# A change to a kernel

A Trainium2 kernel in Tile. Each change is traced through the code before it is run; then its result is given, and at the end why.

## The inputs

From the reference program:

~~~python
D_MODEL = 1024
BATCH = 1
SEQ = 1024
DEPTH = 1
DEC_BATCH = 8
DEC_SEQ = 8
PAST_LEN = 1024
PAGE_SIZE = 128
D_CONV = D_MODEL // 4
D_ATTN = D_MODEL - D_CONV
HEAD_DIM = 64
N_HEADS = D_ATTN // HEAD_DIM
D_IN = 2 * D_CONV + 3 * D_ATTN
CONV_A_WIDTH = 31
DILATED_GROUPS = ((128, 1), (512, 4), (2048, 16))
MAX_WINDOW = 2048
BAND_BLOCK = 128
D_FF = ((8 * D_MODEL // 3 + 255) // 256) * 256
FFN_CONV_WIDTH = 3
EPS = 1e-6
NEG_INF = -1e30
SCALE = HEAD_DIM ** -0.5
kernel_name = 'hymba_conformer_dilated_convffn_step'
_drawn_inputs = setup_inputs
def setup_inputs(seed: int = 0) -> dict:
    key = jax.random.key(seed)
    ks = jax.random.split(key, 24)
    f32 = jnp.float32
    def nrm(k, shape, scale):
        return jax.random.normal(k, shape, f32) * scale
    win = min(MAX_WINDOW, PAST_LEN)
    return {
        'x_prompt': nrm(ks[0], (BATCH, SEQ, D_MODEL), 1.0),
        'x_sample': nrm(ks[1], (DEC_BATCH, DEC_SEQ, D_MODEL), 1.0),
        'cache_k_win': nrm(ks[2], (DEPTH, DEC_BATCH, win, N_HEADS, HEAD_DIM), 1.0),
        'cache_v_win': nrm(ks[3], (DEPTH, DEC_BATCH, win, N_HEADS, HEAD_DIM), 1.0),
        'state_conv_a': nrm(ks[4], (DEPTH, DEC_BATCH, CONV_A_WIDTH - 1, D_CONV), 0.5),
        'state_conv_ffn': nrm(ks[5], (DEPTH, DEC_BATCH, FFN_CONV_WIDTH - 1, D_FF), 1.0),
        'norm_mix_g': 1.0 + nrm(ks[6], (DEPTH, D_MODEL), 0.1),
        'w_in': nrm(ks[7], (DEPTH, D_MODEL, D_IN), D_MODEL ** -0.5),
        'conv_a_w': nrm(ks[8], (DEPTH, CONV_A_WIDTH, D_CONV), CONV_A_WIDTH ** -0.5),
        'conv_a_b': nrm(ks[9], (DEPTH, D_CONV), 0.02),
        'ln_a_g': 1.0 + nrm(ks[10], (DEPTH, D_CONV), 0.1),
        'ln_a_b': nrm(ks[11], (DEPTH, D_CONV), 0.02),
        'w_out': nrm(ks[12], (DEPTH, D_CONV + D_ATTN, D_MODEL), (D_CONV + D_ATTN) ** -0.5),
        'norm_ffn_g': 1.0 + nrm(ks[13], (DEPTH, D_MODEL), 0.1),
        'w_ffn_gate': nrm(ks[14], (DEPTH, D_MODEL, D_FF), D_MODEL ** -0.5),
        'w_ffn_up': nrm(ks[15], (DEPTH, D_MODEL, D_FF), D_MODEL ** -0.5),
        'ffn_conv_w': nrm(ks[16], (DEPTH, FFN_CONV_WIDTH, D_FF), FFN_CONV_WIDTH ** -0.5),
        'ffn_conv_b': nrm(ks[17], (DEPTH, D_FF), 0.02),
        'w_ffn_down': nrm(ks[18], (DEPTH, D_FF, D_MODEL), D_FF ** -0.5),
        'norm_final_g': 1.0 + nrm(ks[19], (D_MODEL,), 0.1),
    }
def setup_inputs(seed=0):
    import zlib
    import numpy as np
    out = dict(_drawn_inputs(seed))
    spreads = {}
    factors = {'conv_a_b': 4.304, 'ln_a_b': 8.0, 'ffn_conv_b': 5.623}
    for name, (base, spread) in spreads.items():
        noise = np.random.default_rng([zlib.crc32(name.encode()), seed]).standard_normal(out[name].shape)
        drawn = base * np.exp(spread * noise) if base else spread * noise
        out[name] = __import__('jax').numpy.asarray(drawn.astype(out[name].dtype))
    for name, factor in factors.items():
        out[name] = (out[name] * factor).astype(out[name].dtype)
    return out
~~~

## The kernel

This version passes the check below. Parts that the changes do not touch are left out, as marked.

~~~python
from contextlib import ExitStack, contextmanager
import numpy as np
import concourse.bass as bass
import concourse.bacc as bacc
import concourse.tile as tile
from concourse import mybir
from concourse.bass_utils import run_bass_kernel_spmd
from concourse.masks import make_identity
F32 = mybir.dt.float32
F32R = mybir.dt.float32r
AF = mybir.ActivationFunctionType
ALU = mybir.AluOpType
PSUM = bass.MemoryType.PSUM
P = 128
D = 1024
S = 1024
B = 8
T = 8
NS = B * T
N = S + NS
KT = D // P
DC = 256
NP = 6
DFF = 2816
NF = DFF // P
CW = 31
NCACHE = 768
NKEY = NCACHE + NS
EPS = 1e-6
BIG = 1e30
LN2 = float(np.log(2.0))
CHUNKS = ((0, 384), (384, 384), (768, 320))
QSPLIT = (3, 3, 3, 3, 3, 3, 2, 2)
TAIL = ((0, 384), (384, 384), (768, 320))
CH = 384
NCH = NCACHE // CH
TB, WB, ZA, ZF, GA = 6, 6, 4, 11, 2
KB, QB, YB, HB, UB, PT = 5, 1, 7, 5, 2, 3
SBUFS = {"S": (3, 3, 2), "U": (3, 3, 1)}
NS1, PN = 4, 4
HEADS = (0, 6)
PARTS = (3, 3, 2)
PUMP, GB = 5, 1
GW = 2 + S + B * (T + 2)
SAMPLE_POS = [p for p in range(512) if p % 16 < 8] + list(range(512, 1024))
C_GMIX, C_GFFN, C_GFIN = 0, 8, 16
C_AW, C_AB, C_LG, C_LB = 24, 24 + 62, 24 + 64, 24 + 66
C_FW, C_FB = 92, 92 + 66
NPAR = C_FB + 22
def trunk_kernel(tc, xT, w_in, w_out, w_gate, w_up, w_down, par, kc, vc, sa, sf, pmask, smask,
                 yT, kT, vT, ca, cas, cf):
    nc = tc.nc
    with (
        tc.tile_pool(name="const", bufs=1) as cp,
        tc.tile_pool(name="big", bufs=TB) as tp,
        tc.tile_pool(name="w", bufs=WB) as wp,
        tc.tile_pool(name="small", bufs=4) as sp,
        tc.tile_pool(name="spill", bufs=1, space=bass.MemoryType.DRAM) as dp,
    ):
        cnt = [0]
        def nm(s):
            cnt[0] += 1
            return f"{s}_{cnt[0]}"
        zone = {}
        @contextmanager
        def zones(name, right=False):
            kw = dict(side=("right" if right else "left"), reuse_waits="tile")
            with (tc.tile_pool(name="sb" + name, bufs=1, **kw) as zone[name],
                  tc.tile_pool(name="ps" + name, bufs=1, space=PSUM, **kw) as zone[name + "ps"]):
                yield
        main = [None, 0]
        @contextmanager
        def main_zone(name, nz):
            with zones(name):
                main[:] = [name, nz]
                yield
        def bank(z, tag, bufs):
            return zone[z + "ps"].tile([P, 512], F32, tag=tag, name=nm(tag), bufs=bufs)
        def zt(z, tag, bufs, s, w=N, dt=F32):
            return zone[z].tile([P, w], dt, tag=tag, name=nm(s), bufs=bufs)
        def keep(s, w=N):
            return tp.tile([P, w], F32, tag="T", name=nm(s))
        def zbig(s, dt=F32, w=N):
            return zt(main[0], "Z", main[1], s, w, dt)
        ident = cp.tile([P, P], F32, name="ident")
        make_identity(nc, ident)
        prm = cp.tile([P, NPAR], F32, name="prm")
        nc.sync.dma_start(prm, par)
        ones = cp.tile([P, P], F32, name="ones")
        nc.vector.memset(ones, 1.0)
        onesc = cp.tile([P, P], F32, name="onesc")
        nc.vector.memset(onesc, 1.0 / DC)
        def col(c):
            return prm[:, c:c + 1]
        def load_w(src, nk, lo_eng):
            w = nk * P
            raw = wp.tile([P, w], F32, tag="W", name=nm("wr"))
            nc.sync.dma_start(raw if len(src.shape) == 2 else raw.rearrange("p (m c) -> p m c", m=src.shape[1]), src)
            hi = wp.tile([P, w], F32R, tag="W", name=nm("wh"))
            nc.scalar.activation(hi, raw, AF.Copy)
            lo = wp.tile([P, w], F32R, tag="W", name=nm("wl"))
            lo_eng.tensor_sub(lo, raw, hi.bitcast(F32))
            return hi.rearrange("p (k c) -> p k c", c=P), lo.rearrange("p (k c) -> p k c", c=P)
        def load_cache(Z, src):
            t = zt(Z, "C", SBUFS[Z][0], "cr", 4 * CH)
            nc.sync.dma_start(t, src)
            return t.rearrange("p (j s) -> p j s", j=4)
        def gemm(w, x, nk, evac, chunks=CHUNKS):
            whi, wlo = w
            for (t0, n) in chunks:
                ps = bank(*gbank[0])
                for k in range(nk):
                    xh, xl = x[k]
                    nc.tensor.matmul(ps[:, :n], whi[:, k, :], xh[:, t0:t0 + n], start=(k == 0), stop=False)
                    nc.tensor.matmul(ps[:, :n], whi[:, k, :], xl[:, t0:t0 + n], start=False, stop=False)
                    nc.tensor.matmul(ps[:, :n], wlo[:, k, :], xh[:, t0:t0 + n], start=False, stop=(k == nk - 1))
                evac(ps, t0, n)
        gbank = [("S", "g", 4)]
        rbank = [("S", "ss", 2)]
        def rstd(sq, div, new, width=N):
            ps = bank(*rbank[0])
            nt = -(-width // P)
            size = [min(P, width - i * P) for i in range(nt)]
            for i, n in enumerate(size):
                nc.tensor.matmul(ps[:n, i:i + 1], sq[:, i * P:i * P + n], ones[:, 0:1], start=True, stop=True)
            v = sp.tile([P, 9], F32, tag="rv", name=nm("rv"), bufs=2)[:, :nt]
            nc.vector.memset(v, 1.0)
            nf = width // P
            nc.vector.tensor_scalar(v[:, 0:nf], ps[:, 0:nf], 1.0 / div, EPS, op0=ALU.mult, op1=ALU.add)
            if nf < nt:
                n = size[-1]
                nc.vector.tensor_scalar(v[:n, nf:nt], ps[:n, nf:nt], 1.0 / div, EPS, op0=ALU.mult, op1=ALU.add)
            r = sp.tile([P, 9], F32, tag="rr", name=nm("rr"), bufs=2)[:, :nt]
            nc.vector.reciprocal(r, v)
            nc.scalar.activation(r, r, AF.Sqrt)
            t = sp.tile([P, 9], F32, tag="rt", name=nm("rt"), bufs=2)[:, :nt]
            nc.vector.tensor_mul(t, r, r)
            nc.vector.scalar_tensor_tensor(t, t, -0.5, v, op0=ALU.mult, op1=ALU.mult)
            nc.vector.scalar_tensor_tensor(r, t, 1.5, r, op0=ALU.add, op1=ALU.mult)
            rb = new("rb")
            for c0 in range(0, width, 512):
                pb = bank(*rbank[0])
                w = min(512, width - c0)
                for i in range(c0 // P, -(-(c0 + w) // P)):
                    n = size[i]
                    nc.tensor.transpose(pb[:, i * P - c0:i * P - c0 + n], r[:n, i:i + 1].to_broadcast([n, P]),
                                        ident[:n, :n])
                nc.scalar.activation(rb[:, c0:c0 + w], pb[:, :w], AF.Copy)
            return rb
        def sum_squares(xs, eng, new, pool=()):
            acc = new("sqa")
            nc.scalar.activation(acc, xs[0], AF.Square)
            for i, x in enumerate(xs[1:]):
                s = new("sq")
                if i + 1 in pool:
                    nc.gpsimd.tensor_mul(s, x, x)
                else:
                    nc.scalar.activation(s, x, AF.Square)
                eng.tensor_add(acc, s, acc)
            return acc
        def scaled_split(x, c):
            hi = zt(main[0], "X", 16, "xh", N, F32R)
            nc.scalar.activation(hi, x, AF.Copy, scale=c)
            lo = zt(main[0], "X", 16, "xl", N, F32R)
            nc.vector.scalar_tensor_tensor(lo, x, c, hi.bitcast(F32), op0=ALU.mult, op1=ALU.subtract)
            return hi, lo
        mixed = [dp.tile([P, N], F32, name=f"mixed{i}") for i in range(KT)]
        def load_mixed(i, raw, new):
            nc.sync.dma_start(raw, mixed[i])
            hi, lo = new("mh"), new("ml")
            nc.scalar.activation(hi, raw, AF.Copy)
            nc.vector.tensor_sub(lo, raw, hi.bitcast(F32))
            return hi, lo
        zs = zones("S", True)
        zs.__enter__()
        za = main_zone("A", ZA)
        za.__enter__()
        x0, w0 = [], []
        for k in range(KT):
            t = keep("x")
            nc.sync.dma_start(t, xT[k * P:(k + 1) * P, :])
            x0.append(t)
            if k < 2:
                w0.append(load_w(w_in[2 - 2 * k], KT, nc.gpsimd if k else nc.vector))
        h = [scaled_split(x0[k], col(C_GMIX + k)) for k in range(KT)]
        R = rstd(sum_squares(x0, nc.vector, zbig, (1, 3, 5)), D, zbig)
        def first_gemms(sg, gp, se):
            ps = [[bank("A", "g", GA), bank("A", "g", GA), bank("S", "g", 4)], [bank("S", "g", 4) for _ in CHUNKS]]
            for k in range(KT):
                xh, xl = h[k]
                for (whi, wlo), banks in zip(w0, ps):
                    for (t0, n), o in zip(CHUNKS, banks):
                        nc.tensor.matmul(o[:, :n], whi[:, k, :], xh[:, t0:t0 + n], start=(k == 0), stop=False)
                        nc.tensor.matmul(o[:, :n], whi[:, k, :], xl[:, t0:t0 + n], start=False, stop=False)
                        nc.tensor.matmul(o[:, :n], wlo[:, k, :], xh[:, t0:t0 + n], start=False, stop=(k == KT - 1))
            for (t0, n), o in zip(CHUNKS, ps[0]):
                nc.scalar.activation(sg[:, t0:t0 + n], o[:, :n], AF.Copy)
            for (t0, n), o in zip(CHUNKS, ps[1]):
                m = min(n, S - t0)
                nc.scalar.activation(gp[:, 30 + t0:30 + t0 + m], o[:, :m], AF.Copy)
                if m < n:
                    nc.scalar.activation(se[:, :, 30:30 + T], o[:, m:n].rearrange("p (b t) -> p b t", t=T), AF.Copy)
            nc.vector.tensor_mul(sg, sg, R)
            nc.scalar.activation(sg, sg, AF.Sigmoid)
            nc.vector.tensor_mul(sg, sg, R)
            nc.vector.tensor_mul(gp[:, 30:30 + S], gp[:, 30:30 + S], sg[:, :S])
            nc.vector.tensor_mul(se[:, :, 30:30 + T], se[:, :, 30:30 + T],
                                 sg[:, S:N].rearrange("p (b t) -> p b t", t=T))
        def a_branch(i):
            gp = keep("gp")
            se = sp.tile([P, B, 30 + T], F32, tag="se", name=nm("se"), bufs=2)
            nc.gpsimd.memset(gp[:, 0:30], 0.0)
            nc.sync.dma_start(se[:, :, 0:30], sa[i])
            sg = zbig("sg")
            def ev_gate(ps, t0, n):
                nc.vector.tensor_mul(sg[:, t0:t0 + n], ps[:, :n], R[:, t0:t0 + n])
                nc.scalar.activation(sg[:, t0:t0 + n], sg[:, t0:t0 + n], AF.Sigmoid)
                nc.vector.tensor_mul(sg[:, t0:t0 + n], sg[:, t0:t0 + n], R[:, t0:t0 + n])
            def ev_val(ps, t0, n):
                m = min(n, S - t0)
                nc.vector.tensor_mul(gp[:, 30 + t0:30 + t0 + m], ps[:, :m], sg[:, t0:t0 + m])
                if m < n:
                    nc.vector.tensor_mul(se[:, :, 30:30 + T], ps[:, m:n].rearrange("p (b t) -> p b t", t=T),
                                         sg[:, S:N].rearrange("p (b t) -> p b t", t=T))
            if i == 0:
                first_gemms(sg, gp, se)
            else:
                gate = load_w(w_in[2 + i], KT, nc.gpsimd)
                val = load_w(w_in[i], KT, nc.gpsimd)
                gemm(gate, h, KT, ev_gate)
                gemm(val, h, KT, ev_val)
            nc.sync.dma_start(ca[i], gp[:, S:S + 30])
            nc.sync.dma_start(cas[i], se[:, :, T:T + 30])
            acc = keep("cacc")
            def conv():
                yield from conv_steps(i, gp, se, acc)
            return acc, conv()
        def conv_steps(i, gp, se, acc):
            accs = acc[:, S:N].rearrange("p (b t) -> p b t", t=T)
            eng = nc.vector
            w0 = C_AW + CW * i
            eng.tensor_scalar(acc[:, :S], gp[:, 0:S], col(w0), col(C_AB + i), op0=ALU.mult, op1=ALU.add)
            eng.tensor_scalar(accs, se[:, :, 0:T], col(w0), col(C_AB + i), op0=ALU.mult, op1=ALU.add)
            for j in range(1, CW):
                eng.scalar_tensor_tensor(acc[:, :S], gp[:, j:j + S], col(w0 + j), acc[:, :S],
                                         op0=ALU.mult, op1=ALU.add)
                eng.scalar_tensor_tensor(accs, se[:, :, j:j + T], col(w0 + j), accs,
                                         op0=ALU.mult, op1=ALU.add)
                yield
        def a_norm(cv):
            for (t0, n) in CHUNKS:
                ps = bank(*rbank[0])
                for i in range(2):
                    nc.tensor.matmul(ps[:, :n], onesc, cv[i][:, t0:t0 + n], start=(i == 0), stop=(i == 1))
                for i in range(2):
                    nc.vector.scalar_tensor_tensor(cv[i][:, t0:t0 + n], ps[:, :n], -1.0, cv[i][:, t0:t0 + n],
                                                   op0=ALU.mult, op1=ALU.add)
            ra = rstd(sum_squares(cv, nc.vector, zbig), DC, zbig)
            for i in range(2):
                o = cv[i]
                nc.vector.scalar_tensor_tensor(o, o, col(C_LG + i), ra, op0=ALU.mult, op1=ALU.mult)
                nc.scalar.activation(o, o, AF.Silu, bias=col(C_LB + i))
                nc.sync.dma_start(mixed[i], o)
        spill = {}
        def by_class(x):
            return x[:, :S].rearrange("p (c j) -> p j c", c=4)
        def project(p, pump):
            W = [load_w(w_in[4 + 6 * c + p], KT, nc.gpsimd) for c in range(3)]
            dq = dp.tile([2, P, 2, S], F32, name=nm("dq"))
            dk = dp.tile([2, 2, 64, S], F32, name=nm("dk"))
            dv = dp.tile([2, S, P], F32, name=nm("dv"))
            if p < NS1:
                new, vn = zt("S", "new", 2, "new", 2 * NS), zt("S", "vn", 2, "vn", P)
            else:
                new, vn = cp.tile([P, 2 * NS], F32, name=nm("new")), cp.tile([P, P], F32, name=nm("vn"))
            vn = vn[:NS, :]
            spill[p] = (dq, dk, dv), new, vn
            xs = {}
            def product(c, chunks):
                if c not in xs:
                    xs[c] = keep("qkv")
                x = xs[c]
                def ev(ps, t0, n):
                    m = min(n, S - t0)
                    nc.vector.tensor_mul(by_class(x)[:, t0 // 4:(t0 + m) // 4, :],
                                         ps[:, :m].rearrange("p (j c) -> p j c", c=4),
                                         R[:, t0:t0 + m].rearrange("p (j c) -> p j c", c=4))
                    if m < n:
                        nc.vector.tensor_mul(x[:, S:N], ps[:, m:n], R[:, S:N])
                gemm(W[c], h, KT, ev, chunks)
            def split_qk(c, hi, lo, cols):
                x = xs[c][:, cols]
                if c == 0:
                    nc.scalar.activation(hi, x, AF.Copy, scale=-0.125)
                    nc.vector.scalar_tensor_tensor(lo, x, -0.125, hi.bitcast(F32), op0=ALU.mult, op1=ALU.subtract)
                else:
                    nc.scalar.activation(hi, x, AF.Copy)
                    nc.vector.tensor_sub(lo, x, hi.bitcast(F32))
            def sample_part(c):
                if c < 2:
                    nc.scalar.activation(new[:, c * NS:(c + 1) * NS], xs[c][:, S:N], AF.Copy,
                                         scale=(1.0 if c else -0.125))
                else:
                    pt = bank(*gbank[0])
                    nc.tensor.transpose(pt[:NS, :P], xs[c][:, S:N], ident)
                    nc.scalar.activation(vn, pt[:NS, :P], AF.Copy)
            def prompt_part(c):
                x = xs[c]
                if c < 2:
                    hi, lo = zbig("qkh", F32R, S), zbig("qkl", F32R, S)
                    split_qk(c, hi, lo, slice(0, S))
                if c == 0:
                    for part, t, eng in ((0, hi, nc.scalar.copy), (1, lo, nc.vector.tensor_copy)):
                        tw = zbig("qw", F32R, S)
                        eng(tw.rearrange("p (n c j) -> p n c j", c=4, j=32),
                            t.bitcast(F32).rearrange("p (c n j) -> p n c j", c=4, j=32))
                        for hd in range(2):
                            for way, u in ((0, t), (1, tw)):
                                nc.sync.dma_start(dq[hd, part * 64:part * 64 + 64, way, :],
                                                  u[hd * 64:hd * 64 + 64, :].bitcast(F32))
                elif c == 1:
                    nc.sync.dma_start(kT[p * P:(p + 1) * P, :], x)
                    for part, t in ((0, hi), (1, lo)):
                        nc.sync.dma_start(dk[:, part], t.bitcast(F32))
                else:
                    nc.sync.dma_start(vT[p * P:(p + 1) * P, :], x)
                    vs = [zbig("vs", F32R, S).rearrange("p (t c d) -> p t c d", c=2, d=64) for _ in range(2)]
                    for i0 in (0, 4):
                        pt = bank(*gbank[0])
                        for i in range(4):
                            nc.tensor.transpose(pt[:, i * P:(i + 1) * P], x[:, (i0 + i) * P:(i0 + i + 1) * P], ident)
                        for hd in range(2):
                            src = pt.rearrange("p (t c) -> p t c", c=P)[:, :, hd * 64:hd * 64 + 64]
                            nc.scalar.activation(vs[hd][:, i0:i0 + 4, 0, :], src, AF.Copy)
                            nc.vector.tensor_sub(vs[hd][:, i0:i0 + 4, 1, :], src,
                                                 vs[hd][:, i0:i0 + 4, 0, :].bitcast(F32))
                    for hd in range(2):
                        nc.sync.dma_start(dv[hd].rearrange("(t p) d -> p t d", p=P),
                                          vs[hd].rearrange("p t c d -> p t (c d)").bitcast(F32))
            for c in range(3):
                product(c, CHUNKS)
                pump()
                sample_part(c)
                prompt_part(c)
        def sample_masks(Z):
            mask = zt(Z, "smk", 1, "smk", NKEY)
            nc.sync.dma_start(mask, smask)
            z = zt(Z, "qz", 1, "qz", 3 * P)
            nc.gpsimd.memset(z, 0.0)
            return mask, z
        def sample_attention(p, Z, masks):
            mask, z = masks
            SB, PB = SBUFS[Z][1:]
            _, new, vn = spill[p]
            za, zg = z[:, :P], [z[:, (1 + g) * P:(2 + g) * P] for g in range(2)]
            for hd in range(2):
                r = slice(hd * 64, hd * 64 + 64)
                src = new[r, :NS]
                nc.vector.tensor_copy(za[r, :].rearrange("p (b c) -> p b c", c=2 * T)[:, :, hd * T:hd * T + T],
                                      src.rearrange("p (b t) -> p b t", t=T))
                for g in range(2):
                    o = 16 * g + hd * T
                    nc.vector.tensor_copy(zg[g][r, :].rearrange("p (j c) -> p j c", c=32)[:, :, o:o + T],
                                          src.rearrange("p (j g t) -> p g j t", g=2, t=T)[:, g])
            st = sp.tile([P, 4], F32, tag="sst", name=nm("sst"), bufs=2)
            y = zt(Z, "S", SB, "sy", NKEY)
            for c in range(NCH):
                ps = bank(Z, "ss", PB)
                n = CH
                first = None
                if c == NCH - 1:
                    n += NS
                    first = nc.tensor.matmul(ps[:, CH:n], za, new[:, NS:], start=True, stop=True)
                for g in range(2):
                    t = load_cache(Z, kc[p, g, c])
                    for j in range(4):
                        with ExitStack() as order:
                            if first:
                                order.enter_context(tc.issue_after(first.ins))
                            nc.tensor.matmul(ps[32 * j:32 * j + 32, :CH], zg[g][:, 32 * j:32 * j + 32], t[:, j],
                                             start=(g == 0), stop=(g == 1))
                nc.vector.tensor_tensor_reduce(out=y[:, c * CH:c * CH + n], in0=ps[:, :n],
                                               in1=mask[:, c * CH:c * CH + n], op0=ALU.add, op1=ALU.min, scale=1.0,
                                               scalar=(st[:, 0:1] if c else 3e38), accum_out=st[:, c:c + 1])
            nc.scalar.activation(y, y, AF.Exp, bias=st[:, 1:2], scale=-1.0, accum_out=st[:, 2:3])
            nc.vector.reciprocal(st[:, 3:4], st[:, 2:3])
            pT = zt(Z, "S", SB, "spt", 7 * P)
            for k0, nk in ((0, 4), (4, 3)):
                pt = bank(Z, "ss", PB)
                for k in range(nk):
                    n = min(P, NKEY - (k0 + k) * P)
                    nc.tensor.transpose(pt[:n, k * P:(k + 1) * P], y[:, (k0 + k) * P:(k0 + k) * P + n], ident)
                for (a, e, n) in ([(0, 4, P)] if k0 == 0 else [(0, 2, P), (2, 3, NS)]):
                    nc.scalar.activation(pT[:n, (k0 + a) * P:(k0 + e) * P], pt[:n, a * P:e * P], AF.Copy)
            o2 = zt(Z, "S", SB, "so", 2 * P)
            for g in range(2):
                po = bank(Z, "ss", PB)
                for j in range(4):
                    nc.tensor.matmul(po[32 * j:32 * j + 32, :P], pT[:NS, 6 * P + 32 * j:6 * P + 32 * j + 32], vn,
                                     start=True, stop=False)
                for c in range(NCH):
                    t = load_cache(Z, vc[p, g, c])
                    for k in range(CH // P):
                        i = CH // P * c + k
                        for j in range(4):
                            nc.tensor.matmul(po[32 * j:32 * j + 32, :P], pT[:, i * P + 32 * j:i * P + 32 * j + 32],
                                             t[:, j, k * P:(k + 1) * P], start=False, stop=(i == 5))
                nc.scalar.activation(o2[:, g * P:(g + 1) * P], po[:, :P], AF.Copy, scale=st[:, 3:4])
            pt = bank(Z, "ss", PB)
            for g in range(2):
                nc.tensor.transpose(pt[:, g * P:(g + 1) * P], o2[:, g * P:(g + 1) * P], ident)
            osm = sp.tile([P, NS], F32, tag="osm", name=nm("osm"), bufs=2)
            for hd in range(2):
                r = slice(hd * 64, hd * 64 + 64)
                for g in range(2):
                    src = pt[r, g * P:(g + 1) * P].rearrange("p (j c) -> p j c", j=4)
                    o = 16 * g + hd * T
                    nc.vector.tensor_copy(osm[r, :].rearrange("p (j g t) -> p g j t", g=2, t=T)[:, g],
                                          src[:, :, o:o + T])
            nc.sync.dma_start(mixed[2 + p][:, S:N], osm)
        loaded = {}
        def load_head(p, hd):
            dq, dk, dv = spill[p][0]
            q = zt("P", "Q", QB, "qs", 2 * S, F32R)
            nc.sync.dma_start(q.bitcast(F32), dq[hd].rearrange("d w s -> d (w s)"))
            ks = []
            for part in range(2):
                t = zt("P", "K", KB, "kk", S, F32R)
                for half in range(2):
                    nc.sync.dma_start(t[64 * half:64 * half + 64].bitcast(F32), dk[hd, part])
                ks.append(t)
            vf = zt("P", "K", KB, "vf", S, F32R).rearrange("p (t d) -> p t d", d=P)
            nc.sync.dma_start(vf.bitcast(F32), dv[hd].rearrange("(t p) d -> p t d", p=P))
            vw = zt("P", "K", KB, "vw", S, F32R).rearrange("p (t d) -> p t d", d=P)
            for c in range(4):
                nc.sync.dma_start(vw[32 * c:32 * c + 32].bitcast(F32),
                                  dv[hd, c * 256:c * 256 + 256].rearrange("(t p) d -> p t d", p=32))
            loaded[p, hd] = q, ks, vf, vw
        def tiny(s, w):
            n = 32 if w <= 32 else P
            return zt("P", f"tiny{n}", (8 if n == 32 else 2), s, n)[:, :w]
        def exchange(a, b, n):
            e = tiny("xe", 32 * n).rearrange("p (i g n k) -> p i g n k", i=4, g=2, k=4)
            own = pmk[:, 2 * 256 + P:]
            for g, v in enumerate((a, b)):
                nc.vector.tensor_mul(e[:, :, g], v[:, None].to_broadcast([P, 4, n, 4]),
                                     own[:, :, None, None].to_broadcast([P, 4, n, 4]))
            ps = bank("P", "s", 2)
            nc.tensor.matmul(ps[:, :32 * n], pmk[:, 2 * 256:2 * 256 + P], e.rearrange("p i g n k -> p (i g n k)"),
                             start=True, stop=True)
            f = tiny("xf", 32 * n).rearrange("p (m k) -> p m k", k=4)
            nc.vector.tensor_mul(f, ps[:, :32 * n].rearrange("p (m k) -> p m k", k=4),
                                 own[:, None].to_broadcast([P, 8 * n, 4]))
            r = tiny("xr", 8 * n)
            nc.vector.tensor_reduce(r, f, axis=mybir.AxisListType.X, op=ALU.add)
            return r.rearrange("p (i g n) -> p g n i", i=4, g=2)
        def scores(p, hd, u):
# ... lines 458 to 461 left out
            def some(jobs):
                ps = bank("P", "s", 2)
                y = zt("P", "Y", YB, "y", 512)
                o = 0
                for (qq, k, mask, n, c) in jobs:
                    for a in range(2):
                        nc.tensor.matmul(ps[:, o:o + n], qq, k[a], start=(a == 0), stop=(a == 1))
                    o += n
                o = 0
                for (qq, k, mask, n, c) in jobs:
                    nc.vector.tensor_tensor_reduce(out=y[:, o:o + n], in0=ps[:, o:o + n], in1=mask, op0=ALU.add,
                                                   op1=ALU.min, scale=1.0, scalar=3e38, accum_out=st[:, c:c + 1])
                    (near if c < 4 else far).append(y[:, o:o + n])
                    o += n
            jobs = []
            for c in range(4):
                n = P * (u + 1)
                jobs.append((q[:, c * 256 + u * P:c * 256 + u * P + P], [k[:, c * 256:c * 256 + n] for k in ks],
                             pmk[:, 512 - n:512], n, 4 + c))
            if u == 0:
                some(jobs)
            else:
                some(jobs[:2])
                some(jobs[2:])
# ... lines 486 to 498 left out
        def weighted(p, hd, u, sc, den, un):
# ... lines 500 to 524 left out
            for jobs in group:
# ... lines 526 to 536 left out
                for ts, v, dst in jobs:
# ... lines 538 to 551 left out
                    o += n
            ot = zt("P", "H", HB, "ot", 512)
            nc.scalar.activation(ot[r0, :], po[r1, :], AF.Copy)
            nc.vector.tensor_add(un[u][r0, :], po[r0, :], ot[r0, :])
        def normalise(p, den, un):
# ... lines 557 to 560 left out
            for u in range(2):
                db = zt("P", "H", HB, "db", 512).rearrange("p (k h d) -> p k h d", k=4, h=2)
                nc.vector.tensor_copy(db, dn[:, u::2].rearrange("p h k -> p k h")[:, :, :, None].to_broadcast([P, 4, 2, 64]))
                rt = bank("P", "t", PT)
                for c in range(4):
                    nc.tensor.transpose(rt[:, c * P:c * P + P], db[:, c].rearrange("p h d -> p (h d)"), ident)
                c = zt("P", "H", HB, "cat", 512)
                nc.vector.tensor_mul(c.rearrange("p (j c) -> p c j", c=4),
                                     rt.rearrange("p (c j) -> p c j", c=4), un[u].rearrange("p (c j) -> p c j", c=4))
                nc.sync.dma_start(mixed[2 + p][:, u * 512:u * 512 + 512], c)
        before = []
        def prompt_heads(i0, i1):
            for i in range(i0, i1):
                p, hd = divmod(i, 2)
                if hd == 0:
                    un = [zt("P", "un", UB, "un", 512) for _ in range(2)]
                    den = sp.tile([P, 32], F32, tag="den", name=nm("den"), bufs=2)
                    den = den.rearrange("p (g n k) -> p g n k", g=2, k=4)
                    state[p] = den, un
                for u in range(2):
                    if (p, hd) not in loaded:
                        load_head(p, hd)
                    sc = scores(p, hd, u)
                    if u == 0 and i + 1 < min(2 * NP, 2 * len(spill)):
                        load_head(*divmod(i + 1, 2))
                    finish()
                    before.append((p, hd, u, sc, *state[p]))
        state = {}
        def finish():
            for b in before:
                weighted(*b)
                if b[1:3] == (1, 1):
                    normalise(b[0], *b[4:])
            before.clear()
        cv, steps = zip(*[a_branch(i) for i in range(2)])
        steps = list(steps)
        def pump(n=PUMP):
            for _ in range(n):
                while steps:
                    try:
                        next(steps[0])
                        break
                    except StopIteration:
                        steps.pop(0)
        masks = sample_masks("S")
        for p in range(NS1):
            project(p, pump)
            sample_attention(p, "S", masks)
            if p == PN:
                pump(100)
                a_norm(cv)
        zs.__exit__(None, None, None)
        gbank[0] = rbank[0] = ("A", "g", GA)
        zp = zones("P", True)
        zp.__enter__()
        pmk = zt("P", "pmk", 1, "pmk", 2 * 256 + P + 4)
        nc.sync.dma_start(pmk, pmask)
        i = 0
        for p in range(NS1, NP):
            prompt_heads(i, HEADS[p - NS1])
            i = HEADS[p - NS1]
            project(p, pump)
            if p == PN:
                pump(100)
                a_norm(cv)
        za.__exit__(None, None, None)
        zr, zg, zu = zones("R"), zones("G"), zones("U")
        zr.__enter__()
        zg.__enter__()
        zu.__enter__()
        gbank[0] = ("G", "g", GB)
        x2 = []
        first = [0]
        def load_part(n, raw, new):
            k0 = first[0]
            first[0] += n
            return k0, [load_mixed(i, raw("mx"), new) for i in range(k0, k0 + n)]
        def out_part(k0, part):
            n = len(part)
            for m in range(KT):
                w = load_w(w_out[m, :, k0 * P:(k0 + n) * P], n, nc.gpsimd)
                if k0 == 0:
                    x2.append(keep("x2") if m >= KT - TB else zt("R", "x2", KT - TB, "x2"))
                    nc.sync.dma_start(x2[m], xT[m * P:(m + 1) * P, :])
                def ev(ps, t0, n, x=x2[m]):
                    nc.vector.tensor_add(x[:, t0:t0 + n], ps[:, :n], x[:, t0:t0 + n])
                gemm(w, part, n, ev)
        def staged(s):
            return zt("G", "XR", 1, s)
        def g_part(s):
            return zt("G", "X", 2 * max(PARTS[:-1]), s, N, F32R)
        part = load_part(PARTS[0], staged, g_part)
        masks = sample_masks("U")
        for p in range(NS1, NP):
            sample_attention(p, "U", masks)
        prompt_heads(i, 2 * NP)
        finish()
        out_part(*part)
        for n in PARTS[1:-1]:
            out_part(*load_part(n, staged, g_part))
        zu.__exit__(None, None, None)
        zg.__exit__(None, None, None)
        zp.__exit__(None, None, None)
        rbank[0] = ("F", "r", 2)
        gbank[0] = ("F", "g", 5)
        zf = main_zone("F", ZF)
        zf.__enter__()
        out_part(*load_part(PARTS[-1], zbig, lambda s: zt("F", "X", 16, s, N, F32R)))
        h2 = [scaled_split(x2[k], col(C_GFFN + k)) for k in range(KT)]
        R2 = rstd(sum_squares(x2, nc.vector, zbig), D, zbig)
        sft = zt("F", "sft", 1, "sft", NF * B * 2).rearrange("p (j b t) -> p j b t", b=B, t=2)
        nc.sync.dma_start(sft, sf)
        cfo = zt("F", "cfo", 1, "cfo", NF * 18).rearrange("p (j c) -> p j c", c=18)
        def ffn_tile(j):
            wg = load_w(w_gate[j], KT, nc.gpsimd)
            wu = load_w(w_up[j], KT, nc.gpsimd)
            gb = zbig("gb", F32, GW)
            gs = gb[:, 2 + S:GW].rearrange("p (b t) -> p b t", t=T + 2)
            nc.gpsimd.memset(gb[:, 0:2], 0.0)
            nc.gpsimd.tensor_copy(gs[:, :, 0:2], sft[:, j])
            def ev_gate(ps, t0, n):
                m = min(n, S - t0)
                nc.vector.tensor_mul(gb[:, 2 + t0:2 + t0 + m], ps[:, :m], R2[:, t0:t0 + m])
                if m < n:
                    nc.vector.tensor_mul(gs[:, :, 2:2 + T], ps[:, m:n].rearrange("p (b t) -> p b t", t=T),
                                         R2[:, S:N].rearrange("p (b t) -> p b t", t=T))
            gemm(wg, h2, KT, ev_gate)
            nc.gpsimd.tensor_copy(cfo[:, j, 0:2], gb[:, S:S + 2])
            nc.gpsimd.tensor_copy(cfo[:, j, 2:18].rearrange("p (b t) -> p b t", t=2), gs[:, :, T:T + 2])
            cvt = zbig("fc", F32, GW)
            W = GW - 2
            nc.vector.tensor_scalar(cvt[:, :W], gb[:, 0:W], col(C_FW + 3 * j), col(C_FB + j),
# ... lines 693 to 696 left out
            nc.scalar.activation(cvt[:, :W], cvt[:, :W], AF.Silu)
            u = zbig("u")
            def ev_up(ps, t0, n):
                nc.vector.tensor_mul(u[:, t0:t0 + n], ps[:, :n], R2[:, t0:t0 + n])
            gemm(wu, h2, KT, ev_up)
            nc.vector.tensor_mul(u[:, :S], u[:, :S], cvt[:, :S])
            cs = cvt[:, 2 + S:GW].rearrange("p (b t) -> p b t", t=T + 2)[:, :, 0:T]
# ... lines 704 to 710 left out
        def down(j0, act):
            nj = len(act)
            for m in range(KT):
                w = load_w(w_down[m, :, j0 * P:(j0 + nj) * P], nj, nc.gpsimd)
                def ev(ps, t0, n, x=x2[m]):
                    nc.vector.tensor_add(x[:, t0:t0 + n], ps[:, :n], x[:, t0:t0 + n])
                gemm(w, act, nj, ev)
        j0, before = 0, None
# ... lines 719 to 755 left out
        def last_norm(acc, t0, n):
            R3 = rstd(acc, D, zbig, n)[:, :n]
            for m in range(KT):
                x = x2[m][:, t0:t0 + n]
                if m % 2 == 0:
                    nc.vector.scalar_tensor_tensor(x, x, col(C_GFIN + m), R3, op0=ALU.mult, op1=ALU.mult)
                else:
                    nc.gpsimd.tensor_mul(x, x, R3)
                    nc.scalar.activation(x, x, AF.Copy, scale=col(C_GFIN + m))
                nc.sync.dma_start(yT[m * P:(m + 1) * P, t0:t0 + n], x)
# ... lines 766 to 773 left out
def _neg_log_count(delta):
    c = ((delta >= 0) & (delta <= 128)).astype(np.int64)
    c += (delta >= 0) & (delta <= 512) & (delta % 4 == 0)
    c += (delta >= 0) & (delta <= 2048) & (delta % 16 == 0)
    return np.where(c > 0, -np.log(np.maximum(c, 1).astype(np.float64)), BIG).astype(np.float32)
def _prompt_mask():
    p = np.arange(P)
    c, j = p // 32, p % 32
    near = 4 * (j[:, None] - j) + c[:, None] - c
    near = np.concatenate([near + P, near], axis=1)
    near = np.where((near >= 0) & (near <= 128), 0.0, BIG)
    e = p[:, None] + P - np.arange(2 * P)
    n = ((e >= 0) & (e <= 128)).astype(np.int64) + ((e >= 0) & (e % 4 == 0))
    far = np.where(n > 0, -np.log(np.maximum(n, 1).astype(np.float64)), BIG)
    same = j[:, None] == j
    own = c[:, None] == np.arange(4)
    return np.concatenate([near, far, same, own], axis=1).astype(np.float32)
def _sample_mask():
    t = np.arange(T)
    out = np.full((B, 2, T, NKEY), BIG, np.float32)
    out[..., :NCACHE] = _neg_log_count(1024 + t[:, None] - np.asarray(SAMPLE_POS))
    for b in range(B):
        out[b, :, :, NCACHE + b * T:NCACHE + b * T + T] = _neg_log_count(t[:, None] - t)
    return out.reshape(P, NKEY)
def kernel(**inputs):
    f = {k: np.asarray(v) for k, v in inputs.items()}
    con = np.ascontiguousarray
    def wtiles(w):
        k, m = w.shape
        return con(w.reshape(k // P, P, m // P, P).transpose(2, 1, 0, 3).reshape(m // P, P, k))
    def cols(v):
        return v.reshape(-1, P).T
# ... lines 806 to 814 left out
    ins = {
        'xT': np.concatenate([f['x_prompt'][0], f['x_sample'].reshape(NS, D)], axis=0).T,
        'w_in': wtiles(w_in), 'w_out': wtiles(f['w_out'][0]),
        'w_gate': wtiles(f['w_ffn_gate'][0]), 'w_up': wtiles(f['w_ffn_up'][0]),
        'w_down': wtiles(f['w_ffn_down'][0]),
        'par': par,
# ... lines 821 to 830 left out
    for k, a in ins.items():
        a = con(a)
        arrays["in_" + k] = a
        args.append(nc.dram_tensor("in_" + k, a.shape, mybir.dt.from_np(a.dtype), kind="ExternalInput").ap())
    for k, s in outs.items():
        args.append(nc.dram_tensor("out_" + k, s, F32, kind="ExternalOutput").ap())
# ... lines 837 to 841 left out
    order = np.arange(S) % 4 * (S // 4) + np.arange(S) // 4
# ... lines 843 to 851 left out
~~~

## The check

Each version is built for the chip and then run in the instruction-level simulator with its race detector on. The run must end, and the outputs must be finite and agree with the reference within bounds. A version can fail by a data race, a semaphore race, a deadlock, NaN or inf, wrong values, a read of memory that it has not written, or a refusal by the build. The simulator fills memory that was never written with NaN and refuses most reads of bytes that still belong to an earlier tile. Tile gives a tile its slot at its first write; tiles of one tag take their slots in the order in which the code first writes them, while other ready work may be reordered; a deadlock over slots is found when the kernel is built.

## Change 1, to the kernel above

~~~diff
--- before.py
+++ after.py
@@ -37,8 +37,8 @@
 TB, WB, ZA, ZF, GA = 6, 6, 4, 11, 2
 KB, QB, YB, HB, UB, PT = 5, 1, 7, 5, 2, 3
 SBUFS = {"S": (3, 3, 2), "U": (3, 3, 1)}
-NS1, PN = 4, 4
-HEADS = (0, 6)
+NS1, PN = 6, 5
+HEADS = ()
 PARTS = (3, 3, 2)
 PUMP, GB = 5, 1
 GW = 2 + S + B * (T + 2)
~~~

### Trace

1. The diff has one hunk, which changes three constants.
 - `NS1, PN` goes from 4, 4 to 6, 5. This touches `if p < NS1` in `project` (where `new` and `vn` live), the loops `range(NS1)` and the two `range(NS1, NP)`, and the place of `a_norm`.
 - `HEADS` goes from `(0, 6)` to `()`. This touches the calls `prompt_heads(i, HEADS[p - NS1])` and the value of `i` afterwards.
 - No pool tag, bufs count or tile shape is edited.

2. Does the empty tuple raise an index error? `HEADS` is indexed only inside `for p in range(NS1, NP)`, now `range(6, 6)`, which has no trips. `i = 0` stands just above it, so `prompt_heads(i, 2 * NP)` later becomes `prompt_heads(0, 12)`. Nothing is raised.

3. Do `new` and `vn` for p = 4 and 5 fit? They now take tags "new" and "vn" in zone S with 2 bufs. Trip p writes them in `sample_part` and reads them in `sample_attention(p, "S", masks)` in the same trip. Pair 4 reuses the slots of pair 2, whose last read came two trips earlier. The four tiles in `cp` disappear, so space shrinks.

4. Is the convolution complete before `a_norm`? Each generator yields 30 times, and each project pumps 3 * 5 = 15 steps, so 60 steps are done at the end of p = 3. At p = 5 `pump(100)` finds nothing left. `a_norm` then uses `rbank[0]` = ("S", "ss", 2), and zone S is still open. Its Z tiles are `sqa`, `sq` and `rb`, three beside `R`, within ZA = 4. At p = 4 and 5 `cv` holds two of the six T slots while each `project` takes three, which leaves one over. This closes.

5. PSUM in that phase: S has g 4 and ss 2, A has g 2, eight banks as before. The pool "psU" now receives no tile, because `sample_attention(p, "U", masks)` has no trips. "psR" is equally empty in the passing version, as no `bank` call names R, so an empty pool builds. The tiles from `sample_masks("U")` are written and never read, which harms nothing.

6. Spill tensors: six sets of `dq`, `dk`, `dv` are now live together instead of up to five before the first heads. Each has its own name from `nm`, and five already had to coexist under bufs=1. Each set's DMAs are written in `prompt_part` before any `load_head`.

7. What else did the earlier `prompt_heads(0, 6)` supply? Writers of `mixed` are:
 - `mixed[0]`, `mixed[1]`: `nc.sync.dma_start(mixed[i], o)` in `a_norm`, all columns.
 - `mixed[2 + p][:, S:N]`: `osm` in `sample_attention`, columns 1024 to 1087.
 - `mixed[2 + p][:, u * 512:u * 512 + 512]`: `normalise(p, ...)`, u = 0 and 1, columns 0 to 1023.
 `normalise` is called only from `finish`, after `b[1:3] == (1, 1)`, and `finish` is called from `prompt_heads` or after it.

8. Who reads `mixed` first? After `za.__exit__` the code runs `part = load_part(PARTS[0], staged, g_part)`. `PARTS[0]` is 3, so `load_mixed` runs for i = 0, 1, 2, each with `nc.sync.dma_start(raw, mixed[i])` over all 1088 columns. For i = 2 this needs the prompt columns of pair 0.
 Before the change, `prompt_heads(0, 6)` at p = 5 queued heads 0 to 5. Its `finish()` calls had emitted pair 0's last entry (0, 1, 1) when head 2 was reached, so `normalise(0)` stood ahead of this load.
 Now no `prompt_heads` call precedes the load; the first is `prompt_heads(i, 2 * NP)`, several lines later.

9. Could Tile move the write ahead of the read? Dependencies follow the traced order. The load is traced first, so `normalise(0)`'s DMA into `mixed[2]` is a write after a read and has to wait for the load. No schedule supplies the data. Could another tensor fill the columns? `mixed[2]` is its own DRAM tile, and only the `S:N` write of `sample_attention(0, ...)` lies before the load. Columns 0 to 1023 are unwritten on all 128 partitions.

10. Consequence: the staged tile receives those bytes, `nc.scalar.activation(hi, raw, AF.Copy)` and `nc.vector.tensor_sub(lo, raw, hi.bitcast(F32))` read them, and `out_part(*part)` would multiply them into `x2`. The fill there is NaN.

11. Remaining places: the second part loads `mixed[3]` to `mixed[5]` after `prompt_heads(0, 12)` and `finish()`, and the last part loads 6 and 7. Those are complete. The prefetch in `prompt_heads` keeps its pattern, with bound min(12, 12); the left-out lines of `scores`, `weighted` and `normalise` are not needed here. No earlier build-time cycle shows in the printed lines.

12. Weighing: the unwritten read of `mixed[2][:, 0:1024]` is certain on every schedule. Nothing else found is a fault. The forecast is a failure as a read of never-written memory, with NaN as what that same read yields downstream.

Verdict before the run: it reads memory that it has not written, or goes out of bounds (chance of passing: 3 in 100).

### Result

The version produced NaN or inf.

~~~text
NonfiniteError: mixed2_82 has 131072 nan elements, 94.11764705882352%
~~~

## Trying a fix

Steps 7 and 8 found this fault. The 131072 NaN elements of `mixed2_82` are 128 partitions times 1024 prompt columns; over 1088 columns that is 94.1176%. `NS1 = 6` set it off. The repair must trace the first `load_part` after `finish()`.

~~~diff
--- before.py
+++ after.py
@@ -650,5 +650,4 @@
         def g_part(s):
             return zt("G", "X", 2 * max(PARTS[:-1]), s, N, F32R)
-        part = load_part(PARTS[0], staged, g_part)
         masks = sample_masks("U")
         for p in range(NS1, NP):
@@ -656,5 +655,5 @@
         prompt_heads(i, 2 * NP)
         finish()
-        out_part(*part)
+        out_part(*load_part(PARTS[0], staged, g_part))
         for n in PARTS[1:-1]:
             out_part(*load_part(n, staged, g_part))
~~~

All twelve heads are now traced, with `normalise(0)`, before any `mixed` tile is loaded, so `mixed[2]` is fully written. The "XR" and "X" tiles keep their tags and bufs, so space is unchanged, and the next part already loads in this place. The remaining risks are a fault hidden behind the NaN in the left-out lines, or the zone U pools with no attention in them; both weigh little. Chance of passing: 88 in 100.

The patched version passed the check.

The pass confirms that tracing the first `load_part` after `finish()` cures the fault and that zone U's pools build without attention; the patched version was not run on a chip. All three constants of the change stay. The first part's loads are now traced behind all the heads; only the load of `mixed[2]` depends on them, through `normalise(0)`. "The repair must trace the first `load_part` after `finish()`" is too strong: by the printed lines, any place after `normalise(0)` serves, such as behind a call that reaches head 2.

## Why change 1 failed

The rule is in the code: a DRAM tile's columns must be written before the load that is traced to read them. Tile orders the later write behind that read and cannot supply the data. Before the change, `prompt_heads(0, 6)` at p = 5 emitted pair 0's `normalise` when head 2 was reached.

The fault is real on a chip too (not run): the load would take whatever HBM held and `out_part` would multiply it into `x2`.

The trace in hindsight. The cause was right, the reported kind was not: step 12 forecast "a read of never-written memory, with NaN as what that same read yields downstream", but the check reported NaN, in `mixed2_82` itself. Steps 7 to 9 decided it: writers listed, first reader found, later write unable to move ahead. Recounted and sound: 15 pumped steps per pair and 60 by p = 3; five spill sets before the first heads in the passing version; eight banks in step 5. The message comes from the simulator, so the build had already accepted the slots and space that steps 3 to 6 weigh. The patched version keeps all three changed constants and passes, so the check found no second fault behind the first. The verdict leaned on no left-out line; `prompt_heads` and `finish` print the calls it needs.

To carry over. When a change moves or empties the calls that produce slices of a DRAM spill tensor, list every writer by column range and check that all of them are traced before the first full-width load; Tile keeps the traced order of a read and a write of the same bytes and does not reverse it.
